# A change to a kernel

A Trainium2 kernel in raw Bass. Each change is traced through the code before it is run; then its result is given, and at the end why.

## The inputs

From the reference program:

~~~python
D_MODEL = 1024
BATCH = 1
SEQ = 1024
DEPTH = 1
PLE_DIM = 256
MIX_WIDTH = D_MODEL
POOL_WIDTH = MIX_WIDTH // 2
POOL_WINDOWS = (2, 4, 8, 16)
N_POOL_GROUPS = len(POOL_WINDOWS)
POOL_GROUP = POOL_WIDTH // N_POOL_GROUPS
HEAD_DIM = 64
ATTN_WIDTH = MIX_WIDTH - POOL_WIDTH
N_Q_HEADS = ATTN_WIDTH // HEAD_DIM
N_KV_HEADS = 2
GQA_GROUP = N_Q_HEADS // N_KV_HEADS
KV_WIDTH = N_KV_HEADS * HEAD_DIM
IN_WIDTH = POOL_WIDTH + ATTN_WIDTH + 2 * KV_WIDTH
WINDOW = 128
BLOCK = 128
D_FF = 4 * D_MODEL
LN_EPS = 1e-5
DEEPNORM_ALPHA = (2 * DEPTH) ** 0.25
DEEPNORM_BETA = (8 * DEPTH) ** -0.25
NEG_INF = -1e30
CHUNK = 64
N_PREV_CHUNKS = 8
BAND = (N_PREV_CHUNKS + 1) * CHUNK
H_A = 8
H_B = 8
W_A = H_A * HEAD_DIM
W_B = H_B * HEAD_DIM
W_MIX = W_A + W_B
W_IN = 3 * W_MIX
REL_CLIP = 128
SB_BLOCK = 128
D_FF_2 = 2816
CONV_WIDTH = 3
N_MOD = 6
EPS = 1e-6
_drawn_inputs = setup_inputs
def setup_inputs(seed=0):
    out = dict(first_inputs(seed))
    for name, value in second_inputs(seed + 1).items():
        if name != "x":
            out[name + "_2"] = value
    return out
def setup_inputs(seed=0):
    import zlib
    import numpy as np
    out = dict(_drawn_inputs(seed))
    spreads = {}
    factors = {'attn_sinks': 8.0, 'ln1_b': 2.676, 'b_ple_gate': 8.0, 'conv_b_2': 5.569}
    for name, (base, spread) in spreads.items():
        noise = np.random.default_rng([zlib.crc32(name.encode()), seed]).standard_normal(out[name].shape)
        drawn = base * np.exp(spread * noise) if base else spread * noise
        out[name] = __import__('jax').numpy.asarray(drawn.astype(out[name].dtype))
    for name, factor in factors.items():
        out[name] = (out[name] * factor).astype(out[name].dtype)
    return out
~~~

## The kernel

This version passes the check below. Parts that the changes do not touch are left out, as marked.

~~~python
import concourse.bass as bass
from concourse import mybir
from contextlib import ExitStack
F32 = mybir.dt.float32
F32R = mybir.dt.float32r
I32 = mybir.dt.int32
ALU = mybir.AluOpType
ACT = mybir.ActivationFunctionType
ds = bass.ds
P = 128
D = 1024
S = 1024
KT = D // P
RT = S // P
HB = 512
# ... lines 16 to 22 left out
WA = 5
BIG = 1e30
# ... lines 25 to 50 left out
        per = [at[0] - loads[0], at[1] - loads[1]]
# ... lines 52 to 58 left out
SEG = stream_table()
class Chain:
    def __init__(self, eng, sem):
        self.eng, self.sem, self.base, self.n, self.at = eng, sem, 0, 0, None
    def enter(self, i, per, first=0):
        self.base += self.n - first * per
        self.at, self.per, self.n = i, per, 0
    def leave(self, times):
        assert self.n == self.per, (self.n, self.per)
        self.base, self.at, self.n = self.base + times * self.per, None, 0
    def link(self, ins):
        ins.then_inc(self.sem, 1)
        self.n += 1
        if self.at is None:
            self.eng.wait_ge(self.sem, self.base + self.n)
        else:
            self.eng.wait_ge(self.sem, self.at * self.per + (self.base + self.n))
def build(nc, x, p, w_in, w_pool, pool_scale, attn_sinks, w_out, ln1_g, ln1_b, w_ff1, w_ff2,
# ... lines 77 to 83 left out
    with ctx:
        ctx.enter_context(nc.allow_non_contiguous_dma("per-feature vectors go to partitions"))
        def sem(name):
            return ctx.enter_context(nc.semaphore(name))
        top = [(nc.sbuf_base + 63) // 64 * 64]
# ... lines 89 to 92 left out
        def place(name, shape, dt, at):
            return nc.alloc_sbuf_tensor_at(name, shape, dt, offset=at)
        KB = 1024
        R_T = region(64 * KB)
        R_A = region(32 * KB)
        R_H = region(32 * KB)
        R_M = region(32 * KB)
        R_S = region(20 * KB)
        R_W = region(10 * KB)
        R_B = region(26 * KB + 64)
        def small(name, shape, dt=F32):
            n = 4
            for s_ in shape[1:]:
                n *= s_
            return place(name, shape, dt, region((n + 31) // 32 * 32))
# ... lines 108 to 114 left out
        rows2 = place("rows2", [P, RT, D], F32, R_H)
# ... lines 116 to 127 left out
        att2 = [qkv_set("2a", R_M, R_M + 8 * KB), qkv_set("2b", R_A, R_A + 8 * KB)]
# ... lines 129 to 161 left out
        d_hi = place("d_hi", [P, S], F32R, R_B + 16 * KB)
        d_lo = place("d_lo", [P, S], F32R, R_B + 20 * KB)
        pT1_hi = place("pT1_hi", [P, RT * 2 * P], F32R, R_B + 8 * KB)
        pT1_lo = place("pT1_lo", [P, RT * 2 * P], F32R, R_B + 16 * KB)
        logit1 = place("logit1", [P, 3, 2 * P + 4], F32, R_H)
        prob1 = place("prob1", [P, RING, 2 * P + 4], F32, R_H + 3200)
        NA = WA * P
# ... lines 169 to 176 stand in the diff
        wt_lo = place("wt_lo", [P, 2, HB], F32R, R_B + 18464)
        mix_gate = place("mix_gate", [P, D], F32, R_B + 22560)
        oa_junk = place("oa_junk", [P, HB], F32, R_B + 22560)
# ... lines 180 to 184 left out
        diag = place("diag", [P, 16, P], F32, R_S + 4 * KB)
        wt_hi = place("wt_hi", [P, 2, HB], F32R, R_A + 28 * KB)
        pw = place("pw", [P, 4, P], F32, R_H)
# ... lines 188 to 194 stand in the diff
        ones = small("ones", [P, P])
        modT = small("modT", [P, 48])
        b_ada = small("b_ada", [P, 48])
        c_col = small("c_col", [P, 8])
        c_act = small("c_act", [P, 8])
        pscale = small("pscale", [P, 4])
# ... lines 201 to 209 left out
        sink = small("sink", [P, 8])
# ... lines 211 to 218 left out
        rinv = small("rinv", [P, 16])
        mx = small("mx", [P, 16])
        nmx = small("nmx", [P, 16])
        den = small("den", [P, 16])
        sden = small("sden", [P, 16])
        eps = small("eps", [P, 2])
        ln_cols = small("ln_cols", [P, 32])
        wcnt_i = small("wcnt_i", [P, 16], I32)
        assert top[0] <= nc.sbuf_usable_end, top[0]
        pd = ctx.enter_context(nc.psum_tensor("pd", [P, 2, 2 * HB], F32))
        pt = ctx.enter_context(nc.psum_tensor("pt", [P, 4, HB], F32))
# ... lines 230 to 235 stand in the diff
        tile_done = sem("tile_done")
        m_rows = sem("m_rows")
        t_free = sem("t_free")
# ... lines 239 to 243 left out
        o_head = sem("o_head")
# ... lines 245 to 247 left out
        jb_lo = sem("jb_lo")
# ... lines 249 to 264 left out
        s_done = sem("s_done")
        nm_ready = sem("nm_ready")
        p_ready = sem("p_ready")
        pt_done = sem("pt_done")
        pt_hi_s = sem("pt_hi_s")
        pt_lo_s = sem("pt_lo_s")
        pv_done = sem("pv_done")
# ... lines 272 to 274 left out
        oc_hi = sem("oc_hi")
        oc_lo = sem("oc_lo")
        sink_e = sem("sink_e")
# ... lines 278 to 284 stand in the diff
        g_in = sem("g_in")
        o_done = sem("o_done")
        row_done = sem("row_done")
# ... lines 288 to 316 left out
        ss_done = sem("ss_done")
        sq_done = sem("sq_done")
        diag_rdy = sem("diag_rdy")
# ... lines 320 to 327 stand in the diff
        b_w = sem("b_w")
        b_t = sem("b_t")
# ... lines 330 to 348 left out
        CH = {n: SEG[n]["chunk"] for n in SEG}
# ... lines 350 to 357 left out
        BSTEPS = [(hh, qt, c) for qt in range(8) for c in range(1 + (qt > 3)) for hh in range(2)]
        NB = len(BSTEPS)
        NS = 4 * NB
        def stick_step(z):
            hh, qt, c = BSTEPS[z % NB]
            nt = qt - 3 if c else min(qt + 1, 4)
            return z // NB, hh, qt, c, nt, 0 if c else qt + 1 - nt
        def half_of(z):
            pair, hh, qt = stick_step(z)[:3]
# ... lines 367 to 370 left out
        JOBS2 = [("V", 0), ("V", 1), ("Q", 0), ("Q", 1), ("K", 0), ("K", 1), ("T", 0), ("T", 1)]
        NJ1, NJ2, NL2 = len(JOBS1), len(JOBS2), 6
        def job_plan(jobs, before, steps, total):
            work = [(e, kind, half, k) for e, (kind, half) in enumerate(jobs) if kind != "T" for k in range(KT)]
            parts = [[] for _ in range(total)]
            rest = work[before:]
            for g, w in enumerate(rest):
                parts[g * steps // len(rest)].append(w)
            for e, (kind, half) in enumerate(jobs):
# ... lines 380 to 397 stand in the diff
            seg = SEG[name]
            u, slot, load, t = seg["rows"][c]
            def val(per, base):
                return base if i is None else i * per + base
# ... lines 402 to 408 left out
            else:
                T = TILE[name] + t
# ... lines 411 to 431 left out
        def _(sp):
# ... lines 433 to 482 left out
            for r in range(RT):
# ... lines 484 to 487 left out
                sp.dma_start(acc[:, r, :], x[r * P:(r + 1) * P, :]).then_inc(x_back[r], 16)
            for c in range(6, 8):
                out_unit(c)
            def ff_units(name, i, i0):
                m, t = 0, 0 if name == "ffa" else 3
                for c, (u, slot, _, _) in enumerate(SEG[name]["rows"]):
                    room(name, None if isinstance(i, int) else i, c)
                    sp.sem_inc(loads, 1)
                    if u == "S":
                        sp.dma_start(raw_k(slot, 0, 8), ff1_t[:, :, ds((i * 4 + (4 * i0 + t)) * P, P)])\
                            .then_inc(raw_in[slot], 16)
                        t += 1
                    else:
# ... lines 501 to 510 stand in the diff
                    sp.dma_start(raw_k(slot, 0, 8), gate_t[:, :, ds((i * 2 + c) * P, P)]).then_inc(raw_in[slot], 16)
                    sp.dma_start(raw_k(slot, 8, 10), ple_t[:, :, ds((i * 2 + c) * P, P)]).then_inc(raw_in[slot], 16)
            def in2_load(name, base, i, c):
                _, slot, _, _ = SEG[name]["rows"][c]
                room(name, i, c)
                at = (base + (c + 2) % 3 * 512) // P + c // 3
                sp.dma_start(raw_k(slot, 0, 8), in2_t[:, :, ds((i * 2 + at) * P, P)]).then_inc(raw_in[slot], 16)
            for i in range(SEG["in2a"]["n"]):
                for c in range(SEG["in2a"]["units"]):
                    if (i, c) == (0, 3):
                        sp.wait_ge(back_cp, KT)
                        for r in range(RT):
                            sp.dma_start(x_mid[r * P:(r + 1) * P, :], acc[:, r, :]).then_inc(mid_out, 16)
# ... lines 524 to 563 left out
        def _(pool):
            def split(name, i, c):
# ... lines 566 to 585 left out
                else:
                    T = TILE[name] + t
# ... lines 588 to 602 left out
                pool.tensor_tensor(hi.rearrange("p (k n) -> p k n", n=P), src.rearrange("p (k n) -> p k n", n=P),
                                   ones[:, :].unsqueeze(1).to_broadcast([P, nk, P]), ALU.mult).then_inc(split_hi, 1)
                pool.wait_ge(split_hi, val(seg["units"], g + 1))
                pool.tensor_tensor(lo, src, hi.bitcast(F32), ALU.subtract).then_inc(w_ready, 1)
            g_n = [0]
            def then(ins):
# ... lines 609 to 615 stand in the diff
            then(pool.memset(eps[:, 1:2], RMS_EPS))
            then(pool.iota(wcnt_i[:, :], pattern=[[1, 16]], base=1, channel_multiplier=0))
            then(pool.iota(bias1[:, 0, :].bitcast(I32), pattern=[[1, 2 * P]], base=-P, channel_multiplier=-1))
            pool.wait_ge(gsetup, g_n[0])
# ... lines 620 to 627 stand in the diff
            pool.sem_inc(base_consts, 1)
            split("in", None, 0)
# ... lines 630 to 635 left out
            then(pool.affine_select(out=bias1[:, :, :], in_=bias1[:, :, :], compare_op=ALU.is_ge, fill=-BIG,
                                    base=P, pattern=[[0, 8], [-1, 2 * P]], channel_multiplier=1))
            pool.wait_ge(gsetup, g_n[0])
            pool.affine_select(out=bias1[:, :, :], in_=bias1[:, :, :], compare_op=ALU.is_gt, fill=-BIG,
                               base=0, pattern=[[0, 8], [1, 2 * P]], channel_multiplier=-1).then_inc(consts, 1)
# ... lines 641 to 652 left out
        def _(pe):
            pe.wait_ge(base_consts, 1)
            def passes(out_ap, a_hi, a_lo, b_hi, b_lo, start, stop, check=False):
                pe.matmul(out_ap, a_hi, b_hi, start=start, stop=False, skip_group_check=check)
                pe.matmul(out_ap, a_hi, b_lo, start=False, stop=False, skip_group_check=check)
                return pe.matmul(out_ap, a_lo, b_hi, start=False, stop=stop, skip_group_check=check)
# ... lines 659 to 790 left out
            def jobs2(i, q, part):
                for e, kind, half, k in part:
                    if k == 0 or kind == "T":
                        if kind != "T" and half == 0:
                            pe.wait_ge(w_ready, i * 6 + (UN["in2a"] + 3 * q + e // 2 + 1))
                        if e in (2, 3):
                            pe.wait_ge(jb_hi, i * (2 * NJ2) + (4 * NJ1 + NJ2 * q + e - 1))
                        elif e < 2:
                            pe.wait_ge(jb_lo, i * (2 * NL2) + (4 * NJ1 + NL2 * q + e - 1))
                        else:
                            pe.wait_ge(jb_lo, i * (2 * NL2) + (4 * NJ1 + NL2 * q + e - 3))
                    if kind == "T":
                        for r in range(4):
                            last = pe.transpose(pd[:, 0, half * HB + r * P:half * HB + (r + 1) * P],
                                                v_cols[:, (4 * half + r) * P:(4 * half + r + 1) * P], ident[:, :])
                    else:
# ... lines 807 to 866 stand in the diff
                if t == 5:
                    pool_mix(3)
                elif 1 <= t <= 3:
# ... lines 870 to 876 left out
            def scores1(g):
                j, hh, qt, n = step1(g)
# ... lines 879 to 883 left out
                b, k0 = slice(64 * hh, 64 * hh + 64), (qt + 1 - n) * P
# ... lines 885 to 1090 left out
            for half in range(2):
                pe.wait_ge(jb_hi, 4 * NJ1 + (3 if half else 1))
                for k in range(KT):
                    alone("K", half, k)
            for half in range(2):
                pe.wait_ge(jb_lo, 4 * NJ1 + 3 + half)
                for r in range(4):
# ... lines 1098 to 1123 stand in the diff
                if z0:
                    pe.wait_ge(b_stick, z0)
                if z0 % NB == 0:
                    pe.wait_ge(jb_lo, 4 * NJ1 + NL2 * (4 + pair) + 4)
                k0 = kt0 * P
                o = [pd[:, 1, hh * HB:hh * HB + nt * P] for hh in range(2)]
# ... lines 1130 to 1136 left out
                if c == 0:
                    for hh in range(2):
                        pe.matmul(o[hh][:, (nt - 1) * P:nt * P], ident_r[:, :], drop_r[:, :], start=False, stop=True,
                                  skip_group_check=True).then_inc(b_s, 1)
# ... lines 1141 to 1275 left out
        def _(act):
# ... lines 1277 to 1312 left out
            for t in range(5):
                tile_out(0, 0, t, evac_att)
                if t:
                    act.wait_ge(pool_mm, t)
                    act.activation(ypool[:, t - 1, :], pt[:, 0:2, :].rearrange("p a b -> p (a b)"), ACT.Copy,
                                   scale=pscale[:, t - 1:t]).then_inc(pool_out, 1)
            tile_out(0, 0, 5, evac_att)
            def stick_weight_hi(ends, q):
                for e, kind, half in ends:
                    u = next_unit(q, e) if kind != "T" and half else None
                    if u is not None:
                        hi, _, src, landed, _ = stick_unit(u)
                        act.wait_ge(*landed)
                        if u == 17:
                            act.wait_ge(w_ready, UN["in2a"] + 17)
                        act.activation(hi, src, ACT.Copy).then_inc(split_hi, 1)
            def job_hi(i, n, kv, ends, q, q_slot=0):
                for e, kind, half in ends:
                    act.wait_ge(jb_done, i * (2 * NJ2) + (n + e + 1))
                    src = pd[:, q_slot if kind == "Q" else 0, half * HB:(half + 1) * HB]
                    cols = slice(half * HB, (half + 1) * HB)
                    if kind == "V":
                        act.activation(v_cols[:, cols], src, ACT.Copy).then_inc(jb_hi, 1)
                    elif kind == "T":
                        act.activation(kv["v"][:, 4 * half:4 * half + 4, 0, :, :],
                                       src.rearrange("p (r h c) -> p r h c", h=2, c=64), ACT.Copy).then_inc(jb_hi, 1)
                    elif kind == "Q":
# ... lines 1340 to 1372 stand in the diff
            def beside1(j, s):
                if j < 3:
                    job_hi(0, NJ1 * (j + 1), att1[(j + 1) % 2], ended(PLAN1[1][s]), None)
                elif s < 8 and s % 2 == 0:
                    if s == 0:
                        act.wait_ge(jb_done, 4 * NJ1)
                    act.activation(actT_hi[:, s // 2, :], ypool[:, s // 2, :], ACT.Copy).then_inc(yp_hi, 1)
                elif s in (8, 10, 12):
                    value_hi((s - 8) // 2)
            def exps1(g):
                n, s = step1(g)[3] * P, g % 16
                act.wait_ge(nm_ready, g + 1)
                if g >= RING:
                    act.wait_ge(pt_done, g + 1 - RING)
                act.activation(prob1[:, g % RING, 0:n + 1], logit1[:, g % 3, 0:n + 1], ACT.Exp,
                               bias=nmx[:, s:s + 1], accum_out=den[:, s:s + 1]).then_inc(p_ready, 1)
            def parts1(g):
                qt, n = step1(g)[2:]
# ... lines 1391 to 1394 left out
                c0 = (2 * qt + 1 - n) * P
# ... lines 1396 to 1412 left out
                if g >= 10 and g % 8 == 6:
                    evac1((g - 14) // 8, 1)
            value_hi(3)
# ... lines 1416 to 1421 stand in the diff
            def turned_rows(name, bs, cols):
                for b in bs:
                    job, kt = TPJ[name] + b, b % 8
# ... lines 1425 to 1430 left out
                    if b % 2:
                        act.activation(actT_hi[:, kt, b // 8 * HB:(b // 8 + 1) * HB], pt[:, job % 4, :], ACT.Identity,
                                       bias=bk, scale=gk).then_inc(tp_odd, 1)
            def norm_rows(name, base, cols):
                for r in range(RT):
                    std_of(base + r)
                    act.wait_ge(shift_rdy, base + r + 1)
                    act.activation(acc[:, r, :], acc[:, r, :], ACT.Identity, bias=nmx[:, r:r + 1],
                                   scale=rinv[:, r:r + 1]).then_inc(row_done, 1)
# ... lines 1440 to 1470 left out
            with act.Fori(0, 7) as i:
                ff_tiles(i)
            ff_tiles(7, True)
            weight_hi("gate", 0, 0)
            weight_hi("gate", 0, 1)
# ... lines 1476 to 1483 stand in the diff
                if c >= 2:
                    act.wait_ge(xt_ready, c - 1)
                act.activation(gate_s[:, c % 2, :], pd[:, c % 2, :], ACT.Sigmoid, bias=b_gate[:, c:c + 1])\
# ... lines 1487 to 1539 left out
            def last_root(half):
                act.wait_ge(sq_rows, half + 1)
                act.activation(rms[:, 4 * half:4 * half + 4], pd[:, 0, half * HB:half * HB + 4], ACT.Sqrt,
                               bias=eps[:, 1:2], scale=1.0 / D).then_inc(rms_rows, 1)
# ... lines 1544 to 1553 left out
            last_square(0)
            last_sig(1)
            act.sem_inc(t_free, 1)
# ... lines 1557 to 1583 stand in the diff
                act.wait_ge(b_s, z + 1)
                if z >= 2:
                    act.wait_ge(b_w, z - 1)
                act.activation(keep[:, z % 2, 0:n], x, ACT.Sigmoid, scale=-1.0).then_inc(b_keep, 1)
# ... lines 1588 to 1590 left out
            def turned_hi(z):
# ... lines 1592 to 1595 left out
                act.activation(wt_hi[:, z % 2, 0:n], pt[:, 2 + z % 2, 0:n], ACT.Copy).then_inc(b_wh, 1)
# ... lines 1597 to 1600 left out
            def mixed_hi(b, bank):
                job, half, kt = TPJ["o2"] + b, b // 4 % 2, b // 8 * 4 + b % 4
# ... lines 1603 to 1725 left out
        def _(dve):
# ... lines 1727 to 1773 left out
            def stick_weight_lo(ends, q):
                for e, kind, half in ends:
                    u = next_unit(q, e) if kind != "T" and half else None
                    if u is not None:
                        hi, lo, src, _, n = stick_unit(u)
                        dve.wait_ge(split_hi, n)
                        dve.tensor_tensor(lo, src, hi.bitcast(F32), ALU.subtract).then_inc(w_ready, 1)
            def job_lo(i, n, kv, ends, q, q_slot=0):
                for e, kind, half in ends:
                    if kind == "V":
                        continue
                    dve.wait_ge(jb_hi, i * (2 * NJ2) + (n + e + 1))
                    src = pd[:, q_slot if kind == "Q" else 0, half * HB:(half + 1) * HB]
                    cols = slice(half * HB, (half + 1) * HB)
                    if kind == "Q":
                        hi, lo = kv["q"]
                        dve.scalar_tensor_tensor(out=lo[:, cols], in0=src, scalar=QSCALE, in1=hi[:, cols].bitcast(F32),
                                                 op0=ALU.mult, op1=ALU.subtract).then_inc(jb_lo, 1)
                    elif kind == "K":
                        hi, lo = kv["k"]
                        dve.tensor_tensor(lo[:, cols], src, hi[:, cols].bitcast(F32), ALU.subtract).then_inc(jb_lo, 1)
                    else:
# ... lines 1796 to 1850 stand in the diff
                                  ALU.subtract).then_inc(oc_lo, 1)
            def beside1(j, s):
                if j < 3:
                    job_lo(0, NJ1 * (j + 1), att1[(j + 1) % 2], ended(PLAN1[1][s]), None)
                elif s < 8 and s % 2 == 0:
                    g = s // 2
                    dve.wait_ge(yp_hi, g + 1)
                    dve.tensor_tensor(actT_lo[:, g, :], ypool[:, g, :], actT_hi[:, g, :].bitcast(F32),
                                      ALU.subtract).then_inc(yp_lo, 1)
                elif s in (8, 10, 12):
                    value_lo((s - 8) // 2)
            def top1(g):
                j, hh, qt, n = step1(g)
# ... lines 1864 to 1960 left out
            def ada_step(i, k):
# ... lines 1962 to 1964 left out
                else:
                    dve.wait_ge(ada_used, i * 8 + (k + 2))
                    ins = dve.scalar_tensor_tensor(out=ada_acc[:, :], in0=ada_raw[:, k % 2, :],
# ... lines 1968 to 2083 left out
            row_diag(1)
            for n in range(1, 2 * KT + 1):
                if n < 2 * KT:
# ... lines 2087 to 2107 stand in the diff
                        pt[:, g % 2, :].rearrange("p (r c) -> p r c", c=P))
            def tails(z):
                pair, hh, qt, c, nt, kt0 = stick_step(z)
                f, n, c1 = hh, nt * P, S - (qt + 1 - kt0 - nt) * P
# ... lines 2112 to 2117 left out
                dve.tensor_tensor(w, w, tail[:, f % 2, c1 - n + 1:c1 + 1], ALU.mult).then_inc(b_w, 1)
# ... lines 2119 to 2243 left out
            def up_tiles(i, name, nh, first, f0, last=False):
                at = 0 if i is None else i
                per = 0 if i is None else 8
                for j in range(nh):
                    dve.wait_ge(x_used, at * per + (first + 2 * j))
                    for v in range(2):
# ... lines 2250 to 2257 left out
                        ins = dve.scalar_tensor_tensor(out=y[:, 2:S], in0=u[:, 0:S - 2], scalar=cw[:, 0, ds(f, 1)],
# ... lines 2259 to 2326 left out
~~~

## The check

Each version is built for the chip and then run in the instruction-level simulator with its race detector on. The run must end, and the outputs must be finite and agree with the reference within bounds. A version can fail by a data race, a semaphore race, a deadlock, NaN or inf, wrong values, a read of memory that it has not written, or a refusal by the build. The simulator fills memory that was never written with NaN and refuses most reads of bytes that still belong to an earlier tile.

## Change 1, to the kernel above

~~~diff
--- before.py
+++ after.py
@@ -169,8 +169,7 @@
         prob2 = place("prob2", [P, 2, NA], F32, R_B)
         pT2_hi = place("pT2_hi", [P, 2, NA], F32R, R_B + 5 * KB)
         pT2_lo = place("pT2_lo", [P, 2, NA], F32R, R_B + 10 * KB)
-        bias2 = place("bias2", [P, 2, NA], F32, R_B + 15 * KB)
-        bias_up = place("bias_up", [P, 2, NA], F32, R_B + 20 * KB)
+        bias2 = [place(f"bias2{b}", [P, 2, NA], F32, R_B + (15 + 5 * b) * KB) for b in range(2)]
         stick = place("stick", [P, 3, HB], F32, R_B)
         tail = place("tail", [P, 2, S + 4], F32, R_B + 6 * KB)
         keep = place("keep", [P, 2, HB], F32, R_B + 14368)
@@ -188,7 +187,6 @@
         pwr_hi = place("pwr_hi", [P, 4, P], F32R, R_H + 2 * KB)
         pwr_lo = place("pwr_lo", [P, 4, P], F32R, R_H + 4 * KB)
         ident = small("ident", [P, P])
-        flip = small("flip", [P, P])
         drop = small("drop", [P, P])
         ident_r = small("ident_r", [P, P], F32R)
         drop_r = small("drop_r", [P, P], F32R)
@@ -230,6 +228,7 @@
         x_mid = nc.dram_tensor("x_mid", [S, D], F32).ap()
         ptT = pt[:, 2:4, :].rearrange("p a b -> p (a b)")
         ext = nc.dram_tensor("rel_ext", [8, 768], F32)
+        rel_rows = nc.dram_tensor("rel_rows", [8, P, 768], F32)
         raw_in = [sem("raw_in0"), sem("raw_in1")]
         split_hi = sem("split_hi")
         w_ready = sem("w_ready")
@@ -278,7 +277,6 @@
         yp_hi = sem("yp_hi")
         yp_lo = sem("yp_lo")
         row_rd = sem("row_rd")
-        bias_cp = sem("bias_cp")
         gb_rows = sem("gb_rows")
         cv_done = sem("cv_done")
         silu_done = sem("silu_done")
@@ -320,8 +318,7 @@
         bc_mm = sem("bc_mm")
         ext_in = sem("ext_in")
         bias_in = sem("bias_in")
-        bias_mm = sem("bias_mm")
-        bias_rdy = sem("bias_rdy")
+        rel_in = sem("rel_in")
         b_s = sem("b_s")
         b_keep = sem("b_keep")
         b_stick = sem("b_stick")
@@ -380,18 +377,18 @@
                 if kind == "T":
                     parts[total - 2 + half].append((e, kind, half, KT - 1))
             return work[:before], parts
-        def s_at(W, s):
-            return (s % 2) * HB if W * P <= HB else 0
-        def ahead(W):
-            return 2 if W * P <= HB else 1
         PLAN1 = job_plan(JOBS1, 0, 11, 16)
         N1 = 64
-        PLAN_A = job_plan(JOBS2, KT, 14, 16)
+        PLAN_A = job_plan(JOBS2, 0, 14, 16)
+        N2 = 64
         PLAN_B = job_plan(JOBS2, 0, 21, NB)
         ALONE = [("V", 0), ("Q", 0), ("V", 1), ("Q", 1), ("K", 0), ("K", 1), ("T", 0), ("T", 1)]
         def step1(g):
             j, s = g // 16, g % 16
             return j, s // 8, s % 8, min(s % 8, 1) + 1
+        def step2(z):
+            qt = z % 8
+            return z // 16, z // 8 % 2, qt, min(qt, WA - 1) + 1
         def ended(part):
             return [(e, kind, half) for e, kind, half, k in part if k == KT - 1]
         def unit_of(name, i, c):
@@ -501,10 +498,16 @@
                         sp.dma_start(raw[:, slot, 0:D], w_ff2[ds((i * 4 + (4 * i0 + m)) * P, P), :])\
                             .then_inc(raw_in[slot], 16)
                         m += 1
+            def rel_copies(h):
+                sp.dma_start(bass.AP(rel_rows, h * (P * 768), [[768, P], [1, 768]]),
+                             bass.AP(ext, h * 768, [[0, P], [1, 768]])).then_inc(rel_in, 16)
             ff_units("ffa", 0, 0)
+            sp.wait_ge(ext_in, 32)
             with sp.Fori(0, SEG["ff"]["n"]) as i:
                 ff_units("ff", i, 0)
+                rel_copies(i)
             ff_units("ffb", 0, SEG["ff"]["n"])
+            rel_copies(7)
             with sp.Fori(0, SEG["gate"]["n"]) as i:
                 for c, (u, slot, _, _) in enumerate(SEG["gate"]["rows"]):
                     room("gate", i, c)
@@ -609,7 +612,6 @@
                 g_n[0] += 1
                 ins.then_inc(gsetup, 1)
             then(pool.memset(ident[:, :], 0.0))
-            then(pool.memset(flip[:, :], 0.0))
             then(pool.memset(ones[:, :], 1.0))
             then(pool.memset(drop[:, :], 0.0))
             then(pool.memset(eps[:, 0:1], LN_EPS))
@@ -620,8 +622,6 @@
             then(pool.tensor_copy(bias1[:, 7, :], bias1[:, 0, :].bitcast(I32)))
             then(pool.affine_select(out=ident[:, :], in_=ident[:, :], compare_op=ALU.not_equal, fill=1.0,
                                     base=0, pattern=[[-1, P]], channel_multiplier=1))
-            then(pool.affine_select(out=flip[:, :], in_=flip[:, :], compare_op=ALU.not_equal, fill=1.0,
-                                    base=-(P - 1), pattern=[[1, P]], channel_multiplier=1))
             then(pool.affine_select(out=drop[:, :], in_=drop[:, :], compare_op=ALU.is_gt, fill=-BIG,
                                     base=0, pattern=[[-1, P]], channel_multiplier=1))
             pool.wait_ge(gsetup, g_n[0])
@@ -807,60 +807,6 @@
                         last = product(half, (3 * q + e // 2 + 1) % 2, half, k)
                     if k == KT - 1:
                         last.then_inc(jb_done, 1)
-            def soft_pair(W, prob, pT_hi, pT_lo, kv, st, i, per, pair, qk_ready, v_ready, before, beside):
-                (q_hi, q_lo), (k_hi, k_lo), v = kv["q"], kv["k"], kv["v"]
-                def scores(s):
-                    hh, qt = s // 8, s % 8
-                    n = min(qt, W - 1) + 1
-                    k0 = (qt - n + 1) * P
-                    if s >= ahead(W):
-                        pe.wait_ge(nm_ready, i * per + (st + s + 1 - ahead(W)))
-                    elif s == 0:
-                        qk_ready()
-                    b = slice(64 * hh, 64 * hh + 64)
-                    for c0 in range(0, n * P, HB):
-                        c1 = min(c0 + HB, n * P)
-                        last = passes(pd[:, 1, s_at(W, s) + c0:s_at(W, s) + c1], q_hi[b, qt * P:(qt + 1) * P],
-                                      q_lo[b, qt * P:(qt + 1) * P], k_hi[b, k0 + c0:k0 + c1],
-                                      k_lo[b, k0 + c0:k0 + c1], True, True)
-                    last.then_inc(s_done, 1)
-                def turn(s):
-                    pe.wait_ge(p_ready, i * per + (st + s + 1))
-                    if s >= ahead(W):
-                        pe.wait_ge(pt_lo_s, i * per + (st + s + 1 - ahead(W)))
-                    for j in range(min(s % 8, W - 1) + 1):
-                        last = pe.transpose(ptT[:, s_at(W, s) + j * P:s_at(W, s) + (j + 1) * P],
-                                            prob[:, s % 2, j * P:(j + 1) * P], ident[:, :])
-                    last.then_inc(pt_done, 1)
-                def outputs(s):
-                    hh, qt = s // 8, s % 8
-                    n = min(qt, W - 1) + 1
-                    if s == 0:
-                        v_ready()
-                        if st or pair:
-                            pe.wait_ge(o_done, i * 2 + pair)
-                    if s == 8:
-                        pe.wait_ge(o_head, i * 2 + (pair + 1))
-                    pe.wait_ge(pt_lo_s, i * per + (st + s + 1))
-                    o = pt[:, qt // 4, (qt % 4) * P:(qt % 4 + 1) * P]
-                    for j in range(n):
-                        kt = qt - n + 1 + j
-                        pe.matmul(o.rearrange("p (a b) -> p a b", b=64), pT_hi[:, s % 2, j * P:(j + 1) * P],
-                                  v[:, kt, :, hh, :],
-                                  start=j == 0, stop=False, skip_group_check=True)
-                        last = pe.matmul(o[:, 0:64], pT_lo[:, s % 2, j * P:(j + 1) * P], v[:, kt, 0, hh, :],
-                                         start=False, stop=j == n - 1, skip_group_check=True)
-                    last.then_inc(pv_done, 1)
-                scores(0)
-                before()
-                for s in range(16):
-                    if s + 1 < 16:
-                        scores(s + 1)
-                    beside(s)
-                    turn(s)
-                    if s:
-                        outputs(s - 1)
-                outputs(15)
             for t in range(6):
                 if t:
                     tile(0, 0, t, 0, t)
@@ -1098,26 +1044,53 @@
                     last = pe.transpose(pd[:, 0, half * HB + r * P:half * HB + (r + 1) * P],
                                         v_cols[:, (4 * half + r) * P:(4 * half + r + 1) * P], ident[:, :])
                 last.then_inc(jb_done, 1)
-            def bias_flip(i, pp):
-                pe.wait_ge(bias_in, i * 32 + (16 * pp + 16))
-                for hh in range(2):
-                    if hh:
-                        pe.wait_ge(bias_cp, i * 4 + (2 * pp + hh))
-                    for c0 in range(0, NA, HB):
-                        c1 = min(c0 + HB, NA)
-                        last = pe.matmul(pt[:, 2 + c0 // HB, 0:c1 - c0], flip[:, :], bias_up[:, hh, c0:c1],
-                                         start=True, stop=True)
-                    last.then_inc(bias_mm, 1)
-            def split_up_to(i, pp, n):
-                pe.wait_ge(jb_lo, i * (2 * NL2) + (4 * NJ1 + NL2 * pp + n))
-            with pe.Fori(0, 2) as i:
-                for pp in range(2):
-                    def before():
-                        jobs2(i, pp + 1, PLAN_A[0])
-                        bias_flip(i, pp)
-                    soft_pair(WA, prob2, pT2_hi, pT2_lo, att2[pp], 64 + 16 * pp, i, 32, 4 + pp,
-                              lambda: split_up_to(i, pp, 4), lambda: split_up_to(i, pp, 6),
-                              before, lambda s: jobs2(i, pp + 1, PLAN_A[1][s]))
+            def scores2(z):
+                pair, hh, qt, n = step2(z)
+                (q_hi, q_lo), (k_hi, k_lo) = att2[pair % 2]["q"], att2[pair % 2]["k"]
+                if z:
+                    pe.wait_ge(nm_ready, N1 + z)
+                if z % 16 == 0:
+                    pe.wait_ge(jb_lo, 4 * NJ1 + NL2 * pair + 4)
+                b, k0 = slice(64 * hh, 64 * hh + 64), (qt - n + 1) * P
+                for c0 in range(0, n * P, HB):
+                    c1 = min(c0 + HB, n * P)
+                    last = passes(pd[:, 1, c0:c1], q_hi[b, qt * P:(qt + 1) * P], q_lo[b, qt * P:(qt + 1) * P],
+                                  k_hi[b, k0 + c0:k0 + c1], k_lo[b, k0 + c0:k0 + c1], True, True)
+                last.then_inc(s_done, 1)
+            def turn2(z):
+                pe.wait_ge(p_ready, N1 + z + 1)
+                if z:
+                    pe.wait_ge(pt_lo_s, N1 + z)
+                for j in range(step2(z)[3]):
+                    last = pe.transpose(ptT[:, j * P:(j + 1) * P], prob2[:, z % 2, j * P:(j + 1) * P], ident[:, :])
+                last.then_inc(pt_done, 1)
+            def outputs2(z):
+                pair, hh, qt, n = step2(z)
+                v = att2[pair % 2]["v"]
+                if z % 16 == 0:
+                    pe.wait_ge(jb_lo, 4 * NJ1 + NL2 * pair + 6)
+                    pe.wait_ge(o_done, 4 + pair)
+                if z % 16 == 8:
+                    pe.wait_ge(o_head, 4 + pair + 1)
+                pe.wait_ge(pt_lo_s, N1 + z + 1)
+                o = pt[:, qt // 4, (qt % 4) * P:(qt % 4 + 1) * P]
+                for j in range(n):
+                    kt = qt - n + 1 + j
+                    pe.matmul(o.rearrange("p (a b) -> p a b", b=64), pT2_hi[:, z % 2, j * P:(j + 1) * P],
+                              v[:, kt, :, hh, :], start=j == 0, stop=False, skip_group_check=True)
+                    last = pe.matmul(o[:, 0:64], pT2_lo[:, z % 2, j * P:(j + 1) * P], v[:, kt, 0, hh, :],
+                                     start=False, stop=j == n - 1, skip_group_check=True)
+                last.then_inc(pv_done, 1)
+            scores2(0)
+            for z in range(N2 + 1):
+                if z < N2:
+                    jobs2(0, 1 + z // 16, PLAN_A[1][z % 16])
+                if z + 1 < N2:
+                    scores2(z + 1)
+                if z < N2:
+                    turn2(z)
+                if z:
+                    outputs2(z - 1)
             def scores3(z0):
                 pair, _, qt, c, nt, kt0 = stick_step(z0)
                 (q_hi, q_lo), (k_hi, k_lo) = att2[pair % 2]["q"], att2[pair % 2]["k"]
@@ -1340,33 +1313,6 @@
                         act.activation(kv["q"][0][:, cols], src, ACT.Copy, scale=QSCALE).then_inc(jb_hi, 1)
                     else:
                         act.activation(kv["k"][0][:, cols], src, ACT.Copy).then_inc(jb_hi, 1)
-            def soft_pair(prob, pT_hi, W, st, sinks, i, per, jobs):
-                def exps(s):
-                    n = (min(s % 8, W - 1) + 1) * P
-                    act.wait_ge(nm_ready, i * per + (st + s + 1))
-                    act.activation(prob[:, s % 2, 0:n], prob[:, s % 2, 0:n], ACT.Exp, bias=nmx[:, s:s + 1],
-                                   accum_out=den[:, s:s + 1]).then_inc(p_ready, 1)
-                def parts(s):
-                    n = (min(s % 8, W - 1) + 1) * P
-                    act.wait_ge(pt_done, i * per + (st + s + 1))
-                    if s >= 2:
-                        act.wait_ge(pv_done, i * per + (st + s - 1))
-                    act.activation(pT_hi[:, s % 2, 0:n], ptT[:, s_at(W, s):s_at(W, s) + n], ACT.Copy).then_inc(pt_hi_s, 1)
-                def sink_exps(hh):
-                    if sinks is not None:
-                        h = sinks + 4 * hh
-                        act.activation(sden[:, 8 * hh:8 * hh + 8], nmx[:, 8 * hh:8 * hh + 8], ACT.Exp,
-                                       bias=sink[:, h:h + 1]).then_inc(sink_e, 1)
-                for s in range(16):
-                    exps(s)
-                    if s:
-                        parts(s - 1)
-                        jobs(s - 1)
-                    if s == 8:
-                        sink_exps(0)
-                parts(15)
-                jobs(15)
-                sink_exps(1)
             def value_hi(j):
                 act.wait_ge(o_evac, 4 * j + 4)
                 act.activation(actT_hi[:, 4 + j, :], o1T[:, j, :], ACT.Copy).then_inc(oc_hi, 1)
@@ -1416,6 +1362,8 @@
             act.sem_inc(t_free, 4)
             act.dma_start(row_a[:, :], spread(ln1_g, 0, D)).then_inc(gb_in, 16)
             act.dma_start(row_b[:, :], spread(ln1_b, 0, D)).then_inc(gb_in, 16)
+            act.dma_start(ext.ap()[:, 511:767], rel_rev[:, 0:256]).then_inc(ext_in, 16)
+            act.dma_start(ext.ap()[:, 0:511].unsqueeze(2), bass.AP(rel_rev.tensor, 0, [[257, 8], [0, 511], [1, 1]])).then_inc(ext_in, 16)
             def std_of(n):
                 act.wait_ge(stat_in, n + 1)
                 act.activation(std[:, n % 2:n % 2 + 1], mv2[:, n % 2, 1:2], ACT.Sqrt, bias=eps[:, 0:1]).then_inc(std_done, 1)
@@ -1476,8 +1424,6 @@
             norm_rows("h2", 8, 16)
             act.wait_ge(m_rows, 80)
             act.dma_start(p_rows[:, :, :], p.rearrange("(r q) n -> q r n", q=P)).then_inc(p_in, 16)
-            act.dma_start(ext.ap()[:, 511:767], rel_rev[:, 0:256]).then_inc(ext_in, 16)
-            act.dma_start(ext.ap()[:, 0:511].unsqueeze(2), bass.AP(rel_rev.tensor, 0, [[257, 8], [0, 511], [1, 1]])).then_inc(ext_in, 16)
             tp_plain("p", range(4), lambda b: hid_hi[:, b % 2, (b // 2) * HB:(b // 2 + 1) * HB])
             def gate_sig(c):
                 act.wait_ge(tile_done, TILE["gate"] + c + 1)
@@ -1557,27 +1503,42 @@
             last_root(0)
             last_square(1)
             last_root(1)
+            act.wait_ge(rel_in, 16 * 8)
+            for pair in range(2):
+                act.dma_start(bias2[pair][:, :, :], bass.AP(rel_rows, 2 * pair * (P * 768) + P - 1,
+                                                            [[767, P], [P * 768, 2], [1, NA]])).then_inc(bias_in, 16)
             back_copy(6)
             for n in range(2 * KT):
                 mod_cols_of(n)
                 if n == 1:
                     back_copy(7)
-            act.wait_ge(ext_in, 32)
             act.wait_ge(mid_out, 16 * RT)
             job_hi(0, 4 * NJ1, att2[0], [(e, kind, half) for e, (kind, half) in enumerate(ALONE)], "alone", 1)
-            with act.Fori(0, 2) as i:
-                for pp in range(2):
-                    def jobs(part):
-                        job_hi(i, 4 * NJ1 + NJ2 * (pp + 1), att2[(pp + 1) % 2], ended(part), pp + 1)
-                    act.wait_ge(o_done, i * 2 + (4 + pp))
-                    act.dma_start(bias_up[:, :, :], bass.AP(ext, i * (4 * 768) + 2 * pp * 768,
-                                                            [[1, P], [768, 2], [1, NA]])).then_inc(bias_in, 16)
-                    jobs(PLAN_A[0])
-                    for hh in range(2):
-                        act.wait_ge(bias_mm, i * 4 + (2 * pp + hh + 1))
-                        act.activation(bias2[:, hh, :], pt[:, 2:4, :].rearrange("p a b -> p (a b)")[:, 0:NA],
-                                       ACT.Copy).then_inc(bias_cp, 1)
-                    soft_pair(prob2, pT2_hi, WA, 64 + 16 * pp, None, i, 32, lambda s: jobs(PLAN_A[1][s]))
+            def bias_load(pair):
+                act.dma_start(bias2[pair % 2][:, :, :], bass.AP(rel_rows, 2 * pair * (P * 768) + P - 1,
+                                                                [[767, P], [P * 768, 2], [1, NA]])).then_inc(bias_in, 16)
+            def exps2(z):
+                s, n = z % 16, step2(z)[3] * P
+                act.wait_ge(nm_ready, N1 + z + 1)
+                act.activation(prob2[:, z % 2, 0:n], prob2[:, z % 2, 0:n], ACT.Exp, bias=nmx[:, s:s + 1],
+                               accum_out=den[:, s:s + 1]).then_inc(p_ready, 1)
+            def parts2(z):
+                n = step2(z)[3] * P
+                act.wait_ge(pt_done, N1 + z + 1)
+                if z >= 2:
+                    act.wait_ge(pv_done, N1 + z - 1)
+                act.activation(pT2_hi[:, z % 2, 0:n], ptT[:, 0:n], ACT.Copy).then_inc(pt_hi_s, 1)
+            for z in range(N2 + 1):
+                if z:
+                    parts2(z - 1)
+                if z < N2:
+                    exps2(z)
+                    if z % 16 == 1 and 16 < z < 48:
+                        bias_load(z // 16 + 1)
+                if z:
+                    q, part = 1 + (z - 1) // 16, ended(PLAN_A[1][(z - 1) % 16])
+                    job_hi(0, 4 * NJ1 + NJ2 * q, att2[q % 2], part, q)
+                    stick_weight_hi(part, q)
             def signs(z):
                 n = stick_step(z)[4] * P
                 x = pd[:, 1, z % 2 * HB:z % 2 * HB + n]
@@ -1796,55 +1757,6 @@
                         v = kv["v"][:, 4 * half:4 * half + 4, :, :, :]
                         dve.tensor_tensor(v[:, :, 1, :, :], src.rearrange("p (r h c) -> p r h c", h=2, c=64),
                                           v[:, :, 0, :, :].bitcast(F32), ALU.subtract).then_inc(jb_lo, 1)
-            def soft_pair(prob, pT_hi, pT_lo, W, bias_ap, st, sinks, o_out, i, per, jobs):
-                def top(s):
-                    n = (min(s % 8, W - 1) + 1) * P
-                    dve.wait_ge(s_done, i * per + (st + s + 1))
-                    if s >= 2:
-                        dve.wait_ge(pt_done, i * per + (st + s - 1))
-                    dve.memset(nmx[:, s:s + 1], 0.0)
-                    link(dve.tensor_tensor_reduce(out=prob[:, s % 2, 0:n], in0=pd[:, 1, s_at(W, s):s_at(W, s) + n],
-                                                  in1=bias_ap(s // 8)[:, W * P - n:W * P], scale=1.0,
-                                                  scalar=-3e38, op0=ALU.add, op1=ALU.max,
-                                                  accum_out=mx[:, s:s + 1]))
-                    if sinks is None:
-                        dve.tensor_scalar(nmx[:, s:s + 1], mx[:, s:s + 1], -1.0, None, ALU.mult)\
-                            .then_inc(nm_ready, 1)
-                    else:
-                        h = sinks + 4 * (s // 8)
-                        dve.tensor_scalar(nmx[:, s:s + 1], mx[:, s:s + 1], sink[:, h:h + 1], -1.0,
-                                          ALU.max, ALU.mult).then_inc(nm_ready, 1)
-                def low(s):
-                    n = (min(s % 8, W - 1) + 1) * P
-                    dve.wait_ge(pt_hi_s, i * per + (st + s + 1))
-                    dve.tensor_tensor(pT_lo[:, s % 2, 0:n], ptT[:, s_at(W, s):s_at(W, s) + n], pT_hi[:, s % 2, 0:n].bitcast(F32),
-                                      ALU.subtract).then_inc(pt_lo_s, 1)
-                def head_out(hh):
-                    dve.wait_ge(pv_done, i * per + (st + 8 * hh + 8))
-                    c = slice(8 * hh, 8 * hh + 8)
-                    if sinks is not None:
-                        dve.wait_ge(sink_e, 2 * sinks + hh + 1)
-                        link(dve.tensor_tensor(den[:, c], den[:, c], sden[:, c], ALU.add))
-                    link(dve.reciprocal(rinv[:, c], den[:, c]))
-                    o = pt[:, 0:2, :].rearrange("p a (b n) -> p (a b) n", n=P)
-                    link(dve.tensor_copy(o_out(hh), o[:, :, 0:64]))
-                    link(dve.tensor_tensor(o_out(hh), o_out(hh), o[:, :, 64:P], ALU.add))
-                    if hh == 0:
-                        dve.sem_inc(o_head, 1)
-                    last = dve.tensor_tensor(o_out(hh), o_out(hh),
-                                             rinv[:, c].unsqueeze(2).to_broadcast([P, 8, 64]), ALU.mult)
-                    if hh == 1:
-                        last.then_inc(o_done, 1)
-                for s in range(16):
-                    top(s)
-                    if s == 9:
-                        head_out(0)
-                    if s:
-                        low(s - 1)
-                        jobs(s - 1)
-                low(15)
-                jobs(15)
-                head_out(1)
             def value_lo(j):
                 dve.wait_ge(oc_hi, j + 1)
                 dve.tensor_tensor(actT_lo[:, 4 + j, :], o1T[:, j, :], actT_hi[:, 4 + j, :].bitcast(F32),
@@ -2087,21 +1999,54 @@
                     scale_cols(n)
                 mod_rest(n - 1)
             dve.sem_inc(x_used, 8)
-            def rows_of(i, col):
-                return rows2[:, :, ds(i * 256 + col, 64)]
             job_lo(0, 4 * NJ1, att2[0], [(e, kind, half) for e, (kind, half) in enumerate(ALONE)], "alone", 1)
-            with dve.Fori(0, 2) as i:
-                ch.enter(i, 2 * (16 + 2 * 3))
-                for pp in range(2):
-                    dve.wait_ge(bias_cp, i * 4 + (2 * pp + 2))
-                    dve.memset(bias2[0:64, :, 576:640], -BIG).then_inc(bias_rdy, 1)
-                    dve.memset(bias2[64:128, :, 0:64], -BIG).then_inc(bias_rdy, 1)
-                    dve.wait_ge(bias_rdy, i * 4 + (2 * pp + 2))
-                    soft_pair(prob2, pT2_hi, pT2_lo, WA, lambda hh: bias2[:, hh, :], 64 + 16 * pp, None,
-                              lambda hh: rows_of(i, (2 * pp + hh) * 64), i, 32,
-                              lambda s: job_lo(i, 4 * NJ1 + NJ2 * (pp + 1), att2[(pp + 1) % 2],
-                                               ended(PLAN_A[1][s]), pp + 1))
-            ch.leave(2)
+            def mask_bias(pair):
+                dve.wait_ge(bias_in, 16 * (pair + 1))
+                dve.memset(bias2[pair % 2][0:64, :, 576:640], -BIG)
+                link(dve.memset(bias2[pair % 2][64:128, :, 0:64], -BIG))
+            def top2(z):
+                pair, hh, _, n = step2(z)
+                s, n = z % 16, n * P
+                dve.wait_ge(s_done, N1 + z + 1)
+                if z >= 2:
+                    dve.wait_ge(pt_done, N1 + z - 1)
+                dve.memset(nmx[:, s:s + 1], 0.0)
+                link(dve.tensor_tensor_reduce(out=prob2[:, z % 2, 0:n], in0=pd[:, 1, 0:n],
+                                              in1=bias2[pair % 2][:, hh, NA - n:NA], scale=1.0,
+                                              scalar=-3e38, op0=ALU.add, op1=ALU.max,
+                                              accum_out=mx[:, s:s + 1]))
+                dve.tensor_scalar(nmx[:, s:s + 1], mx[:, s:s + 1], -1.0, None, ALU.mult).then_inc(nm_ready, 1)
+            def low2(z):
+                n = step2(z)[3] * P
+                dve.wait_ge(pt_hi_s, N1 + z + 1)
+                dve.tensor_tensor(pT2_lo[:, z % 2, 0:n], ptT[:, 0:n], pT2_hi[:, z % 2, 0:n].bitcast(F32),
+                                  ALU.subtract).then_inc(pt_lo_s, 1)
+            def head_out(g):
+                dve.wait_ge(pv_done, N1 + 8 * g + 8)
+                c = slice(8 * (g % 2), 8 * (g % 2) + 8)
+                o_out = rows2[:, :, 64 * g:64 * g + 64]
+                link(dve.reciprocal(rinv[:, c], den[:, c]))
+                o = pt[:, 0:2, :].rearrange("p a (b n) -> p (a b) n", n=P)
+                link(dve.tensor_copy(o_out, o[:, :, 0:64]))
+                link(dve.tensor_tensor(o_out, o_out, o[:, :, 64:P], ALU.add))
+                dve.sem_inc(o_done if g % 2 else o_head, 1)
+                last = dve.tensor_tensor(o_out, o_out, rinv[:, c].unsqueeze(2).to_broadcast([P, 8, 64]), ALU.mult)
+                if g == 7:
+                    last.then_inc(o_done, 1)
+            mask_bias(0)
+            mask_bias(1)
+            for z in range(N2 + 2):
+                if z < N2:
+                    top2(z)
+                if 1 <= z <= N2:
+                    low2(z - 1)
+                    q, part = 1 + (z - 1) // 16, ended(PLAN_A[1][(z - 1) % 16])
+                    job_lo(0, 4 * NJ1 + NJ2 * q, att2[q % 2], part, q)
+                    stick_weight_lo(part, q)
+                if z >= 9 and (z - 9) % 8 == 0:
+                    head_out((z - 9) // 8)
+                if z in (28, 44):
+                    mask_bias(z // 16 + 1)
             def rows3_of(g):
                 head, hf = g // 4 * 2 + g % 2, g // 2 % 2
                 return (rows2[:, 4 * hf:4 * hf + 4, HB + 64 * head:HB + 64 * head + 64],
~~~

### Trace

1. Hunks in order.
   - `bias2` becomes two buffers, at R_B+15K and R_B+20K. `bias_up`, `flip`, `bias_cp`, `bias_mm` and `bias_rdy` go.
   - DRAM `rel_rows` [8,128,768] and semaphore `rel_in` arrive.
   - `PLAN_A` starts with 0 work items instead of 8, and `step2` and `N2 = 64` arrive.
   - SP gains `rel_copies`. Pool loses `flip`.
   - PE gets a flat 64-step loop on `pd[:, 1]`, `ptT` and `pt[:, 0:2]`.
   - ACT moves the `ext` writes earlier, loads biases from `rel_rows`, runs `exps2` and `parts2`, and calls `stick_weight_hi`.
   - DVE gets `mask_bias`, `top2`, `low2` and `head_out`, with changed `o_done` increments.

2. Bias geometry. The old result was row p = `ext[127-p+c]`, made by the flip matmul. The new source offset is 127 + 767p + c = 768p + (127-p+c). For p=0, c=639 the column is 766; for p=127, c=0 it is 0. The head stride is `P * 768` and the base is `2 * pair * (P * 768)`. The values agree with the old form.

3. Who writes `ext`? `[:, 511:767]` and `[:, 0:511]` cover columns 0..766. `rel_copies` reads `[1, 768]`, so column 767 is read although no printed line writes it. The old `bias_up` load ended at 127+639=766. The stray value lands in column 767 of `rel_rows`, and step 2 shows that no bias load takes it. No computed value depends on it. Whether a DRAM-to-DRAM copy of such a word is refused cannot be read from the code, so this remains a risk.

4. Order around `rel_rows`. SP waits `ext_in` >= 32, the total of two DMAs. ACT issues these before its ff work, so the wait forms no visible cycle. With heads 0..6 in a seven-trip loop (ACT has `Fori(0, 7)`) and head 7 afterwards, eight copies give 128, and ACT waits `16 * 8`. Only the full total is awaited, so mixed arrivals do no harm there. SP's own trip count, `SEG["ff"]["n"]`, is left out.

5. First bias loads. ACT issues pair 0 and then pair 1 back to back, both with `.then_inc(bias_in, 16)` and no wait between. DVE runs `mask_bias(0)`: `dve.wait_ge(bias_in, 16 * (pair + 1))`, so 16. Can that wait pass without load 0? The Trainium skill's DMA page says a DMA's sixteen increments come from engines finishing independently, and that with two DMAs in flight on one semaphore, early completions of the later can fill the count of the earlier. For example, 15 from load 0 and 1 from load 1 make 16.

6. Does another line order load 0 before `mask_bias(0)`? DVE's `job_lo(... "alone" ...)` follows ACT's `jb_hi`, and ACT gets there after issuing the loads, with no printed wait on `bias_in`. The PE and the other waits shown do not observe the loads either. The queue does not help, since completion is not FIFO per issuing engine. So the memsets at `bias2[0][0:64, :, 576:640]` and `[64:128, :, 0:64]` may run before load 0 has landed, and a late write would undo the mask. `top2(0)` adds no bias wait. `mask_bias(1)` waits 32, which is complete, but it comes after the first memsets. The old code had one load outstanding, consumed through `bias_mm` before the next.

7. Later loads. ACT's `bias_load` at z=17 targets buffer 0 as pair 2. `exps2(17)` has waited for top 17, so tops 0..15 have finished reading. At z=33, pair 3 targets buffer 1 after top 33. DVE masks at z=28 (wait 48) and z=44 (wait 64). Is load 2 landed before load 3 is issued? At ACT z=33, `nm_ready` N1+34 implies DVE passed z=28 and its wait for 48. Only one load is outstanding in each case, so these are sound.

8. Score and transpose PSUM. `scores2(z)` writes up to 640 columns, two banks of `pd[:, 1]`, after `nm_ready` N1+z, hence after top z-1. `turn2(z)` waits `pt_lo_s` N1+z, hence low z-1. At z=1, 31 and 63 the same counts hold. `top2(z)` rewrites `prob2[z%2]` after turn z-2. `parts2` waits `pv_done` N1+z-1, hence outputs z-2. These close.

9. Job plan: 48 items over 14 parts. Job 0 ends at item 7 in part 2, and job 2 starts at item 16 in part 4. K half 1 ends in part 13, and the T jobs sit in parts 14 and 15. `scores2(16)`, issued in PE trip 15, needs the Q and K lows, the last of them from part 13, which ACT and DVE do in trip 14. `outputs2(16)` in trip 17 needs T1, evacuated in trip 16. No cycle appears.

10. Heads. `outputs2(8)` in trip 9 waits `o_head` 5, which `head_out(0)` gives at DVE z=9 after `pv_done` N1+8. `outputs2(16)` waits `o_done` 5 from `head_out(1)` at z=17. `outputs2(24)` waits `o_head` 6 from group 2. The `sem_inc` follows a linked add, so PSUM has been read. Group 63's end is at z=65, covered by `range(N2 + 2)`.

11. The final `o_done`: groups 1, 3, 5, 7 bring it from 4 to 8, and the extra `last.then_inc` makes 9, where the old code ended at 8 after the last multiply. A later reader of `rows2` waiting for 8 would be early. Those waits are left out, so this stays open.

12. Region and splits. The bias loads are now issued before `back_copy(6)`, into R_B+15K..25K. The late users of those bytes are left out. `stick_weight_hi` and `stick_weight_lo` call `next_unit`, also left out; each side calls them with the same `part` and `q`, and DVE waits `split_hi`.

13. Weighing. The firmest fault is step 5: threshold 16 can be met by increments of two unordered DMAs, which is a semaphore ambiguity present on the first trip, with a memset-against-DMA overlap as its consequence. The unwritten column of step 3 is met earlier but harms no value, so it ranks below. The extra `o_done` comes next. The forecast is a semaphore race on `bias_in`.

Verdict before the run: it fails with a semaphore race (chance of passing: 27 in 100).

### Result

The version produced NaN or inf.

~~~text
NonfiniteError: rel_ext has 128 nan elements, 0.13020833333333331%
~~~

## Trying a fix

Step 3 named it: `rel_copies` reads `ext` column 767, which neither `ext` write fills. Repeated over `P` rows that makes 128 NaN of 128 * 768 elements, the printed percentage. Copying columns 0..766 suffices. Step 5's `bias_in` count is mended too: `mask_bias(0)` must wait for both loads.

~~~diff
--- before.py
+++ after.py
@@ -500,6 +500,6 @@
                         m += 1
             def rel_copies(h):
-                sp.dma_start(bass.AP(rel_rows, h * (P * 768), [[768, P], [1, 768]]),
-                             bass.AP(ext, h * 768, [[0, P], [1, 768]])).then_inc(rel_in, 16)
+                sp.dma_start(bass.AP(rel_rows, h * (P * 768), [[768, P], [1, 767]]),
+                             bass.AP(ext, h * 768, [[0, P], [1, 767]])).then_inc(rel_in, 16)
             ff_units("ffa", 0, 0)
             sp.wait_ge(ext_in, 32)
@@ -2002,5 +2002,5 @@
             job_lo(0, 4 * NJ1, att2[0], [(e, kind, half) for e, (kind, half) in enumerate(ALONE)], "alone", 1)
             def mask_bias(pair):
-                dve.wait_ge(bias_in, 16 * (pair + 1))
+                dve.wait_ge(bias_in, 16 * max(pair + 1, 2))
                 dve.memset(bias2[pair % 2][0:64, :, 576:640], -BIG)
                 link(dve.memset(bias2[pair % 2][64:128, :, 0:64], -BIG))
~~~

Both `ext` writes together fill columns 0..766, and the bias loads take no column above 766, so no unwritten word is read. The first two masks now wait for 32, the full total of both loads; thresholds 48 and 64 stay. Still open are the earlier use of the `bias2` bytes at R_B + 15 KB to 25 KB and the extra `o_done` increment, both resting on left-out lines. A pass is somewhat likelier than not. Chance of passing: 60 in 100.

The patched version passed the check.

The pass confirms the narrowed copy and the raised count together; neither hunk ran alone, so the run does not prove the need for the second, and nothing ran on a chip. Both cure what they address. The first masks' overlap with load 1 is given up. "`mask_bias(0)` must wait for both loads" holds only while both loads count on one semaphore with load 1 unordered: one semaphore per buffer would serve too, and so would issuing load 1 only after load 0 has landed. The ninth `o_done` increment and the earlier use of the `bias2` bytes still rest on left-out lines; the passing run reported no fault in either.

## Why change 1 failed

The check itself gives the deciding rule: memory never written holds NaN, and reading it can fail a version whether or not the value is used later. `sp.wait_ge(ext_in, 32)` covers both writes, so lateness is not the cause. Before the change, `ext` was read only to offset 127 + 639 = 766, the last column written.

On a chip this read would carry a meaningless word into an unused column, so by the code only the checker objects.

The trace in hindsight. Step 3 found the exact read but closed with "cannot be read from the code", and step 13 set it aside because it "harms no value". The check fails such a read whatever becomes of the value. `[1, 768]` beside columns 0 to 766 settled it, ahead of `bias_in`.

The `bias_in` ambiguity of steps 5 and 6 stands by the code: load 1's increments are ordered neither after the wait for 16 nor after load 0's increments. No run reported it. The patched version waits for 32, the total of both loads, and so removes it.

The ninth `o_done` of step 11 is real as arithmetic, 4 + 4 + 1, and the patched version keeps it: the count reaches 8 before the last multiply. Its run passed, so the check found no harm there. Giving group 7 its one increment on the multiply would restore the old final count.

Step 10 says "Group 63" where group 7 is meant; its z=65 and its `range(N2 + 2)`, whose last z is 65, are right.

To carry over. When a change adds a read of a whole padded row, compare its extent with the columns actually written. Under a check that refuses a read of unwritten memory, a DMA copy that reads an unwritten padding word, as here, fails the run even if nothing uses the value afterwards.
